# A change to a kernel

A Trainium2 kernel in raw Bass. Each change is traced through the code before it is run; then its result is given, and at the end why.

## The inputs

From the reference program:

~~~python
D_MODEL = 1024
BATCH = 1
SEQ = 512
DEPTH = 2
CHUNK = 64
Q_BLOCK = 128
EPS = 1e-6
ML_HEADS = 4
ML_HD = 256
ML_W = ML_HEADS * ML_HD
ML_CONV = 4
GLA_HEADS = 4
GLA_DK = 64
GLA_DV = 128
GLA_WK = GLA_HEADS * GLA_DK
GLA_W = GLA_HEADS * GLA_DV
GLA_RANK = 16
GLA_TAU = 16.0
DSA_HEADS = 4
DSA_HD = 128
DSA_W = DSA_HEADS * DSA_HD
IDX_HEADS = 8
IDX_DIM = 64
TOPK_MAX = 256
REL_BUCKETS = 32
REL_MAX_DIST = 128
D_MIX = ML_W + GLA_W + DSA_W
COLUMN_LAYOUT = (
    ('ml_q', ML_W), ('ml_k', ML_W), ('ml_v', ML_W), ('ml_o', ML_W), ('ml_z', ML_W),
    ('ml_i', ML_HEADS), ('ml_f', ML_HEADS),
    ('gla_q', GLA_WK), ('gla_k', GLA_WK), ('gla_v', GLA_W), ('gla_a', GLA_RANK), ('gla_r', GLA_W),
    ('dsa_q', DSA_W), ('dsa_k', DSA_W), ('dsa_v', DSA_W), ('dsa_z', DSA_W),
    ('idx_q', IDX_HEADS * IDX_DIM), ('idx_k', IDX_DIM), ('idx_w', IDX_HEADS),
)
N_IN = sum(width for _, width in COLUMN_LAYOUT)
DEPTH_2 = 1
RWKV_HEAD_DIM = 64
DECAY_LORA = 64
N_DIR = 2
def setup_inputs(seed=0):
    out = dict(first_inputs(seed))
    for name, value in second_inputs(seed + 1).items():
        if name != "x":
            out[name + "_2"] = value
    return out
def setup_inputs(seed=0):
    import zlib
    import numpy as np
    out = dict(_drawn_inputs(seed))
    spreads = {}
    factors = {'ml_conv_b': 6.492,
     'ml_b_i': 64.0,
     'ml_norm_g': 3.843,
     'gla_b_a': 8.0,
     'gla_norm_g': 6.122,
     'dsa_q_g': 8.0,
     'dsa_k_g': 8.0,
     'rel_bias': 5.349,
     'rwkv_w2_2': 22.35,
     'rwkv_a2_2': 8.0,
     'rwkv_k_k_2': 16.924,
     'rwkv_k_a_2': 3.056,
     'rwkv_ln_w_2': 15.224,
     'rwkv_ln_b_2': 64.0,
     'da_lq2_2': 3.403,
     'da_lk2_2': 6.97,
     'da_subln_w_2': 12.445,
     'norm_ple_2': 200.0,
     'da_lq1_2': 3.726,
     'da_lk1_2': 3.182,
     'norm_ffn_2': 3.507,
     'rwkv_r_k_2': 3.645}
    for name, (base, spread) in spreads.items():
        noise = np.random.default_rng([zlib.crc32(name.encode()), seed]).standard_normal(out[name].shape)
        drawn = base * np.exp(spread * noise) if base else spread * noise
        out[name] = jnp.asarray(drawn.astype(out[name].dtype))
    for name, factor in factors.items():
        out[name] = (out[name] * factor).astype(out[name].dtype)
    return out
~~~

## The kernel

This version passes the check below. Parts that the changes do not touch are left out, as marked.

~~~python
from contextlib import ExitStack, contextmanager
import math
import concourse.bass as bass
from concourse import mybir
F32 = mybir.dt.float32
F32R = mybir.dt.float32r
ALU = mybir.AluOpType
ACT = mybir.ActivationFunctionType
AX_X = mybir.AxisListType.X
P = 128
S = 512
T = S // P
D = 1024
KD = D // P
# ... lines 15 to 21 left out
NRAW = 3
NSPLIT = 2
WORK, ARENA = 30, 50
NB = 8
EPS = 1e-6
ML_H, ML_T = 4, 8
GLA_H = 4
# ... lines 29 to 56 left out
DONE = object()
# ... lines 58 to 60 left out
        self.eng, self.sem, self.n = eng, sem, 0
# ... lines 62 to 81 left out
class Side:
    def __init__(self, names, tensor=None, scalar=None, vector=None):
        self.names, self.tensor, self.scalar, self.vector = names, tensor, scalar, vector
def together(*sides):
    def run(engine):
        def program(eng, sem):
            left = [(side.tensor, side.scalar, side.vector)[engine](eng, sem) for side in sides]
            while left:
                left = [p for p in left if next(p, DONE) is not DONE]
                yield
        return program
    return Side([n for side in sides for n in side.names], run(0), run(1), run(2))
def turns(n):
    for _ in range(n):
        yield
def later(side, granules):
    def shift(program, n):
        def shifted(eng, sem):
            yield from turns(n)
# ... lines 101 to 107 stand in the diff
        jobs += unit["jobs"]
        for n in range(unit["granules"]):
            unit_of.append((u, n))
            inner = sum(1 for a, b in unit_of if b < units[a]["granules"] - 1)
            done_at.append(("jobs", len(jobs)) if n == unit["granules"] - 1 else ("inner", inner))
    assert len(unit_of) == len(weights)
    bank, before, last_in = [], [], {}
    for u in units:
        for n, _ in enumerate(u["jobs"]):
            b = u["in"][n] if "in" in u else len(bank) % u.get("banks", banks)
            before.append(last_in.get(b))
            bank.append(b)
            last_in[b] = len(bank) - 1
    total = list(weights) + list(ahead)
    to_split = len(weights) + (NSPLIT if ahead else 0)
    loaded, split = (0, 0) if begun is None else (NRAW, begun_split)
    def raw_of(g):
        return (g + (begun or 0)) % NRAW
    def split_of(g):
        return (g + (begun or 0)) % NSPLIT
    def loads_of(g):
        return 16 * ((g - loaded) // NRAW + 1)
    def of(eng, upto):
        return sum(1 for job in jobs[:upto] if job.get(eng))
    side = side or Side([], *[(lambda eng, sem: iter(())) for _ in range(3)])
    loads = norm or ()
    with stage(nc, *side.names, *(arrivals.names if arrivals else ()), "loaded", "xn_ready", "mm_ready", "tile_free", "granule_used", "act_evac", "dve_evac", "dve_own", "high_ready", "low_ready", "x_high", "late", "stored",
               "x_low", "constants_set", *[f"raw{i}_loaded" for i in range(NRAW)], *[f"arrived{k}" for k in range(len(arrive))]) as (block, sem):
# ... lines 136 to 139 left out
        def _(sp):
            for k, (dst, src) in enumerate(arrive):
# ... lines 142 to 144 left out
            for g, src in enumerate(total):
                if g < loaded or (arrive and g == 0):
                    continue
                if g - NRAW >= split:
                    sp.wait_ge(sem["low_ready"], 2 * (g - NRAW + 1 - split))
                for at, (name, value), dst, extra in late:
                    if at == g:
                        sp.wait_ge(sem[name], value)
                        sp.dma_start(dst, extra).then_inc(sem["late"], 16)
# ... lines 154 to 156 left out
            for name, value, dst, src in stores:
                sp.wait_ge(sem[name], value)
                sp.dma_start(dst, src).then_inc(sem["stored"], 16)
            if stores:
                sp.wait_ge(sem["stored"], 16 * len(stores))
            if late:
                sp.wait_ge(sem["late"], 16 * len(late))
# ... lines 164 to 167 left out
        def _(pe):
            g = 0
            beside = side.tensor(pe, sem)
            for u, unit in enumerate(units):
                for n in range(unit["granules"]):
# ... lines 173 to 184 left out
                    for at, (i, k) in enumerate(order):
# ... lines 186 to 196 left out
                        if all_first and u + n + i + k == 0:
                            pe.wait_ge(sem["x_low"], len(splits))
# ... lines 199 to 220 left out
        def _(act):
            def high(g):
                if g >= loaded:
                    act.wait_ge(sem[f"raw{raw_of(g)}_loaded"], loads_of(g))
                act.activation(m.wh[:, split_of(g), :], m.raw[:, raw_of(g), :], ACT.Copy).then_inc(sem["high_ready"], 1)
            beside = side.scalar(act, sem)
            held_at = {g - 1: program(act, sem) for g, program in held}
            if arrivals:
                lead = arrivals.scalar(act, sem)
                next(lead)
                high(0)
                next(lead)
                high(1)
                next(lead)
            for n, (x, h, l) in enumerate(splits[0:4] if scaled else ()):
                act.wait_ge(sem["xn_ready"], n + 1)
                act.activation(h, x, ACT.Copy).then_inc(sem["x_high"], 1)
            for g in range(split, 0 if arrivals else min(NSPLIT, len(weights))):
                high(g)
            if constants:
                act.wait_ge(sem["constants_set"], len(constants))
            for n, (x, h, l) in enumerate(splits):
                if scaled and n < 4:
                    continue
                if scaled:
                    act.wait_ge(sem["xn_ready"], min(n + 1, KD))
                act.activation(h, x, ACT.Copy).then_inc(sem["x_high"], 1)
            for g, (u, n) in enumerate(unit_of):
                next(beside, DONE)
                if n == units[u]["granules"] - 1:
                    for i, job in enumerate(units[u]["jobs"]):
                        if job.get("act"):
                            j = units[u]["first"] + i
                            act.wait_ge(sem["mm_ready"], j + 1)
                            job["act"](act, job["out"](m.ps[:, bank[j], :])).then_inc(sem["act_evac"], 1)
                if g in held_at:
                    next(held_at[g])
                if g + NSPLIT < to_split:
                    wait_used(act, g)
                    high(g + NSPLIT)
                if g in held_at:
                    next(held_at[g], DONE)
            for _ in beside:
                pass
        @block.gpsimd
        def _(pool):
            for dst, value in constants:
                pool.memset(dst, value).then_inc(sem["constants_set"], 1)
            for g in range(split, to_split):
                if g >= NSPLIT:
                    wait_used(pool, g - NSPLIT)
                pool.wait_ge(sem["high_ready"], g + 1 - split)
# ... lines 273 to 278 stand in the diff
            if arrivals:
                for _ in arrivals.vector(dve, sem):
                    pass
            beside = side.vector(dve, sem)
            if scaled:
                by, rstd, program = scaled
                lead = program(dve, sem)
                for n, (x, h, l) in enumerate(splits):
                    if n >= 4:
                        dve.wait_ge(sem["x_low"], n - 3)
                    dve.scalar_tensor_tensor(out=x, in0=m.xT[:, n, :], scalar=by[:, n:n + 1], in1=rstd,
                                             op0=ALU.mult, op1=ALU.mult).then_inc(sem["xn_ready"], 1)
                    if n:
                        x, h, l = splits[n - 1]
                        dve.wait_ge(sem["x_high"], n)
                        dve.tensor_tensor(l, x, h.bitcast(F32), ALU.subtract).then_inc(sem["x_low"], 1)
                    next(lead, DONE)
                x, h, l = splits[-1]
                dve.wait_ge(sem["x_high"], len(splits))
# ... lines 298 to 300 left out
            for n, (x, h, l) in enumerate(() if scaled else splits):
                dve.wait_ge(sem["x_high"], n + 1)
                dve.tensor_tensor(l, x, h.bitcast(F32), ALU.subtract).then_inc(sem["x_low"], 1)
            for u, n in unit_of:
                if n == units[u]["granules"] - 1:
                    for i, job in enumerate(units[u]["jobs"]):
                        j = units[u]["first"] + i
                        if job.get("dve"):
                            if job.get("act"):
                                dve.wait_ge(sem["act_evac"], of("act", j + 1))
# ... lines 311 to 316 stand in the diff
def feature_job(src, col, width=P, kt=4, kw=256, **evac):
    def ops(n, wh, wl):
        wh, wl = (w.rearrange("p (k n) -> p k n", n=kw)[:, :, col:col + width] for w in (wh, wl))
        return [(n * kt + k, [(wh[:, k, :], src.high(n * kt + k)), (wl[:, k, :], src.high(n * kt + k)),
                              (wh[:, k, :], src.low(n * kt + k))]) for k in range(kt)]
    return dict(ops=ops, out=(lambda ps: ps[0:width, :]), **evac)
def token_job(src, t, col=0, width=256, kt=4, kw=256, **evac):
    ts = slice(t * P, (t + 1) * P)
# ... lines 325 to 331 left out
def copy_to(dst, scale=None):
    if scale is None:
        return dict(act=lambda e, ps: e.activation(dst, ps, ACT.Copy))
    return dict(act=lambda e, ps: e.activation(dst, ps, ACT.Copy, scale=scale))
# ... lines 336 to 349 left out
def head_norms(nc, m, items, width, post, rs, eps=None):
    with stage(nc, "sq_ready", "sum_ready", "log_ready", "rstd_ready", "tile_done", "dve_own") as (block, sem):
        g = len(items[0])
        @block.scalar
        def _(act):
            for i, tiles in enumerate(items):
                if i >= 2:
                    act.wait_ge(sem["sum_ready"], i - 1)
                for n, x in enumerate(tiles):
                    act.activation(m.tmp[:, (i % 2) * 2 + n, :], x, ACT.Square).then_inc(sem["sq_ready"], 1)
            for i in range(len(items)):
                act.wait_ge(sem["sum_ready"], i + 1)
                act.activation(rs[:, i, :], m.ps[:, i % 8, :], ACT.Ln, bias=m.eps if eps is None else eps, scale=1.0 / width).then_inc(sem["log_ready"], 1)
            act.wait_ge(sem["log_ready"], len(items))
            for i in range(len(items)):
                act.activation(rs[:, i, :], rs[:, i, :], ACT.Exp, scale=-0.5).then_inc(sem["rstd_ready"], 1)
# ... lines 366 to 379 left out
def norm_side(m, name, items, width, post, squares, rs, bank, starts, ready, order):
# ... lines 381 to 394 left out
    def scalar(act, sem):
        turn = 0
        for i in range(len(items) + 1):
# ... lines 398 to 407 left out
            if i:
                act.wait_ge(sem[total], i)
                act.activation(rs[i - 1], m.ps[:, bank, :], ACT.Ln, bias=m.eps, scale=1.0 / width).then_inc(sem[log], 1)
            if i < len(items):
                for n in range(g):
                    act.activation(squares[:, (i * g + n) % 2, :], items[i][n], ACT.Square).then_inc(sem[sq], 1)
        act.wait_ge(sem[log], len(items))
        for n, i in enumerate(order):
            if n and n % 4 == 0:
                yield
            act.activation(rs[i], rs[i], ACT.Exp, scale=-0.5).then_inc(sem[rstd], 1)
# ... lines 419 to 430 left out
def split_side(name, items):
    high, low = f"{name}_high", f"{name}_low"
    def scalar(act, sem):
        turn = 0
        for turn_at, ready, x, h, l in items:
# ... lines 436 to 440 left out
            act.activation(h, x, ACT.Copy).then_inc(sem[high], 1)
# ... lines 442 to 451 left out
    return Side([high, low], lambda pe, sem: iter(()), scalar, vector)
def arrival_sides(m, name, bank, gain, xn, squares):
    done, high, low, sq, added, total, log, rstd = (f"{name}_{n}" for n in ("xn", "high", "low", "sq", "added", "sum", "log", "rstd"))
    pairs = KD // 2
    def lead_scalar(act, sem):
        def squared(k):
            act.wait_ge(sem[f"arrived{k + 1}"], 16)
            act.activation(squares[:, k, :], m.xT[:, k, :], ACT.Square).then_inc(sem[sq], 1)
        def to_high(k):
            act.wait_ge(sem[done], k + 1)
            act.activation(m.x.high(k), xn[:, k, :], ACT.Copy).then_inc(sem[high], 1)
# ... lines 463 to 475 left out
    def lead_vector(dve, sem):
        dve.wait_ge(sem["arrived0"], 16)
        def by_gain(k):
            dve.wait_ge(sem[f"arrived{k + 1}"], 16)
            dve.tensor_scalar(xn[:, k, :], m.xT[:, k, :], gain[:, k:k + 1], None, ALU.mult).then_inc(sem[done], 1)
# ... lines 481 to 492 left out
    def tensor(pe, sem):
        yield from turns(4)
        pe.wait_ge(sem["arrived9"], 16)
        pe.wait_ge(sem[added], KD - 1)
        pe.matmul(m.ps[:, bank, :], m.ones, squares[:, 0, :], start=True, stop=True).then_inc(sem[total], 1)
    def scalar(act, sem):
        yield from turns(2)
        act.wait_ge(sem[total], 1)
        act.activation(m.tmp[:, 0, :], m.ps[:, bank, :], ACT.Ln, bias=m.eps, scale=1.0 / D).then_inc(sem[log], 1)
        act.wait_ge(sem[log], 1)
        act.activation(m.tmp[:, 1, :], m.tmp[:, 0, :], ACT.Exp, scale=-0.5).then_inc(sem[rstd], 1)
    nothing = lambda eng, sem: iter(())
    return Side([], nothing, lead_scalar, lead_vector), Side([done, high, low, sq, added, total, log, rstd], tensor, scalar, nothing)
def renormalise_side(m, name, gain, xn, at, inner, jobs):
    done, high, low = (f"{name}_{n}" for n in ("again", "again_high", "again_low"))
    def scalar(act, sem):
        yield from turns(at + 3)
        for k in range(KD):
# ... lines 511 to 517 left out
            act.activation(m.x.high(k), xn[:, k, :], ACT.Copy).then_inc(sem[high], 1)
        yield
    def vector(dve, sem):
        yield from turns(at + 2)
        dve.wait_ge(sem[name + "_rstd"], 1)
        dve.wait_ge(sem[name + "_low"], KD)
# ... lines 524 to 534 left out
    return Side([done, high, low], lambda pe, sem: iter(()), scalar, vector)
def scaled_side(m, name, bank, ends, counts, gain, xn, keep=None, loads=0):
    sq, taken, pair, total, log, rstd, done, high, low = (f"{name}_{n}" for n in ("sq", "taken", "pair", "sum", "log", "rstd", "xn", "high", "low"))
    acc, two = m.rs[:, 1, :], (m.tmp[:, 2, :], m.tmp[:, 3, :])
    pairs = KD // 2
    def tensor(pe, sem):
        yield from turns(2 * ends[-1] + 4)
        pe.wait_ge(sem[taken], pairs)
        pe.matmul(m.ps[:, bank, :], m.ones, acc, start=True, stop=True).then_inc(sem[total], 1)
    def scalar(act, sem):
        turn = 0
        for u in range(pairs):
# ... lines 547 to 551 left out
            for k in range(2):
                act.wait_ge(sem["dve_evac"], counts[u] - 1 + k)
                act.activation(two[k], m.xT[:, 2 * u + k, :], ACT.Square).then_inc(sem[sq], 1)
            for k in range(2 * u, 2 * u + 2):
                act.wait_ge(sem[done], k + 1)
                act.activation(m.x.high(k), xn[:, k % 4, :], ACT.Copy).then_inc(sem[high], 1)
        yield
        act.wait_ge(sem[total], 1)
        act.activation(m.tmp[:, 0, :], m.ps[:, bank, :], ACT.Ln, bias=m.eps, scale=1.0 / D).then_inc(sem[log], 1)
        act.wait_ge(sem[log], 1)
        act.activation(m.tmp[:, 1, :] if keep is None else keep, m.tmp[:, 0, :], ACT.Exp, scale=-0.5).then_inc(sem[rstd], 1)
        yield
    def vector(dve, sem):
        turn = 0
        for u in range(pairs):
# ... lines 567 to 570 left out
            if loads and u == 0:
                dve.wait_ge(sem["late"], 16 * loads)
            if u >= 2:
                dve.wait_ge(sem[low], 2 * u - 2)
            for k in range(2 * u, 2 * u + 2):
                dve.tensor_scalar(xn[:, k % 4, :], m.xT[:, k, :], gain[:, k:k + 1], None, ALU.mult).then_inc(sem[done], 1)
            dve.wait_ge(sem[sq], 2 * u + 2)
            if u == 0:
                dve.tensor_tensor(acc, two[0], two[1], ALU.add).then_inc(sem[taken], 1)
            else:
                dve.wait_ge(sem[taken], u)
                dve.tensor_tensor(two[0], two[0], two[1], ALU.add).then_inc(sem[pair], 1)
                dve.wait_ge(sem[pair], u)
                dve.tensor_tensor(acc, acc, two[0], ALU.add).then_inc(sem[taken], 1)
            for k in range(2 * u, 2 * u + 2):
                dve.wait_ge(sem[high], k + 1)
                dve.tensor_tensor(m.x.low(k), xn[:, k % 4, :], m.x.high(k).bitcast(F32), ALU.subtract).then_inc(sem[low], 1)
        yield
        dve.wait_ge(sem[rstd], 1)
        if loads:
            dve.wait_ge(sem["late"], 16 * (loads + 1))
        yield
# ... lines 593 to 599 stand in the diff
        pe.matmul(m.ps[:, bank, :], m.ones, acc, start=True, stop=False)
        for k in range(2):
            pe.wait_ge(sem["fin_sq"], KD - 1 + k)
            ins = pe.matmul(m.ps[:, bank, :], m.ones, two[k], start=False, stop=(k == 1))
        ins.then_inc(sem["fin_sum"], 1)
    def scalar(act, sem):
        turn = 0
        for u in range(pairs):
# ... lines 608 to 626 stand in the diff
        turn = 0
        for u in range(pairs):
            while turn < ends[u]:
                yield
                turn += 1
            for f in range(2 * u, 2 * u + 2):
                dve.wait_ge(sem["sigmoid_ready"], f + 1)
                if f == 0:
                    dve.wait_ge(sem["act_evac"], act_jobs)
# ... lines 636 to 641 stand in the diff
                    dve.tensor_tensor(acc, two[0], two[1], ALU.add).then_inc(sem["fin_taken"], 1)
                else:
                    dve.wait_ge(sem["fin_taken"], u)
                    own.op(dve.tensor_tensor(two[0], two[0], two[1], ALU.add))
# ... lines 646 to 658 stand in the diff
    def conv(dve, ps, own):
        own.op(dve.tensor_scalar(acc, ps, cw[:, 48 + i:49 + i], cb[:, i:i + 1], ALU.mult, ALU.add))
        for back in range(1, 4):
            own.wait()
            c = cw[:, (3 - back) * 16 + i:(3 - back) * 16 + i + 1]
            ins = dve.scalar_tensor_tensor(out=acc[:, back:S], in0=ps[:, 0:S - back], scalar=c, in1=acc[:, back:S],
                                           op0=ALU.mult, op1=ALU.add)
            if back < 3:
# ... lines 667 to 669 left out
def distance_bias_side(m, banks, vec, loads):
    bucket, rel, flip, halves = m.bias_bucket, m.bias_rel, m.bias_flip, m.rs[0:4, 1:3, 0:320]
    def tensor(pe, sem):
        yield from turns(6)
        pe.wait_ge(sem["late"], 16 * loads)
        for a in range(2):
            ins = pe.matmul(m.ps[0:4, banks[a], 0:320], rel, bucket[:, a, :], start=True, stop=True)
        ins.then_inc(sem["vec_ready"], 1)
        yield from turns(30)
        pe.wait_ge(sem["late"], 16 * (loads + 1 + DSA_H))
        pe.wait_ge(sem["relu_ready"], (T - 1) * IDX_H)
        for h in range(DSA_H):
            if h >= 2:
                pe.wait_ge(sem["flipped"], h - 1)
            pe.matmul(m.ps[:, banks[h % 2], :], flip, m.bias_toep[:, h, :], start=True, stop=True).then_inc(sem["flip_ready"], 1)
            if h == 1:
                yield from turns(2)
    def scalar(act, sem):
        yield
        act.wait_ge(sem["late"], 16 * loads)
        yield from turns(3)
        act.wait_ge(sem["vec_ready"], 1)
        for a in range(2):
            act.activation(halves[:, a, :], m.ps[0:4, banks[a], 0:320], ACT.Copy).then_inc(sem["vec_copied"], 1)
        yield from turns(15)
        for h in range(DSA_H):
            act.wait_ge(sem["flip_ready"], h + 1)
            act.activation(m.bias_toep[:, h, :], m.ps[:, banks[h % 2], :], ACT.Copy).then_inc(sem["flipped"], 1)
# ... lines 698 to 702 left out
    for h in range(DSA_H):
        src = bass.AP(tensor=flat.tensor, offset=flat.offset + h * 640, ap=[[1, P], [1, S]])
        bounce.append((9, ("late", 16 * (loads + 1)), m.bias_toep[:, h, :], src))
    return Side(["vec_ready", "vec_copied", "flip_ready", "flipped"], tensor, scalar, lambda dve, sem: iter(())), bounce
def mlstm_rows(m):
    return (m.rows[0:ML_H, n, :] for n in range(6))
def mlstm_gates(m, bank, jobs_before_qk, dve_base=0):
# ... lines 710 to 736 left out
    def scalar(act, sem):
# ... lines 738 to 740 left out
        own.op(act.activation(lf, ab, ACT.Exp, scale=-1.0))
        own.wait()
        act.activation(lf, lf, ACT.Ln, bias=1.0).then_inc(sem["log_ready"], 1)
        yield from turns(4)
        act.wait_ge(sem["u_ready"], 1)
        own.op(act.activation(em, em, ACT.Exp, scale=-1.0))
# ... lines 747 to 762 left out
def mlstm_last(m, bank, start):
    den, em, scale = m.ps[0:ML_H, 5, :], m.rows[0:ML_H, 1, :], m.rs[0:ML_H, 2, :]
# ... lines 765 to 778 left out
    return Side(["last_own", "den_ready"], tensor, lambda act, sem: iter(()), vector)
def mlstm_side(m, after, act_jobs, dve_jobs, flips=0):
# ... lines 781 to 829 left out
    def scalar(act, sem):
        yield from turns(after)
        def numerators(h):
            act.wait_ge(sem["ml_num_done"], T * (h + 1))
            act.activation(m.yT[:, 2 * h:2 * h + 2, :], m.ps[:, 3:5, :], ACT.Copy).then_inc(sem["ml_num_copied"], 1)
        for n, (h, j) in enumerate(steps):
            act.wait_ge(sem["ml_arg_ready"], n + 1)
            a = m.tmp[:, n % 2, 0:S - j * P]
            act.activation(a, a, ACT.Exp, scale=-1.0).then_inc(sem["ml_exp_ready"], 1)
# ... lines 839 to 887 left out
def mlstm_norm(m, bank, start):
# ... lines 889 to 906 left out
    def scalar(act, sem):
        yield from turns(start)
        for h in range(ML_H):
# ... lines 910 to 912 left out
            for e in range(2):
                act.activation(m.ml_squares[:, e, :], m.yT[:, 2 * h + e, :], ACT.Square).then_inc(sem["ml_sq"], 1)
            yield from turns(2)
        act.wait_ge(sem["ml_total"], 1)
        act.activation(rstd, rstd, ACT.Ln).then_inc(sem["ml_log"], 1)
        act.wait_ge(sem["ml_log"], 1)
        act.activation(rstd, rstd, ACT.Exp, scale=-0.5).then_inc(sem["ml_rstd"], 1)
# ... lines 920 to 935 left out
def gla_side(m, banks, qkv_jobs, act_jobs):
# ... lines 937 to 943 left out
    def tensor(pe, sem):
# ... lines 945 to 950 left out
        for i in range(2):
            pe.wait_ge(sem["scaled"], 2 * i + 2)
# ... lines 953 to 979 left out
        pe.wait_ge(sem["scaled"], 4)
# ... lines 981 to 1010 left out
    def vector(dve, sem):
# ... lines 1012 to 1026 left out
        for i in range(2):
# ... lines 1028 to 1030 left out
            dve.scalar_tensor_tensor(out=q[:, i, :], in0=q[:, i, :], scalar=64 ** -0.5, in1=eq[:, i, :],
                                     op0=ALU.mult, op1=ALU.mult).then_inc(sem["scaled"], 1)
            dve.tensor_tensor(k[:, i, :], k[:, i, :], ek[:, i, :], ALU.mult).then_inc(sem["scaled"], 1)
# ... lines 1034 to 1064 left out
    def scalar(act, sem):
# ... lines 1066 to 1071 left out
        for i in range(2):
            act.activation(ek[:, i, :], ek[:, i, :], ACT.Ln, bias=1.0).then_inc(sem["gla_log_ready"], 1)
        yield
        for i in range(2):
            act.wait_ge(sem["gla_cum_ready"], i + 1)
            act.activation(ek[:, i, :], eq[:, i, :], ACT.Exp, scale=-1.0 / 16).then_inc(sem["gla_exp_ready"], 1)
            act.wait_ge(sem["gla_exp_ready"], 2 * i + 1)
            act.activation(eq[:, i, :], eq[:, i, :], ACT.Exp, scale=1.0 / 16).then_inc(sem["gla_exp_ready"], 1)
        yield
        for i in range(2):
            act.wait_ge(sem["gla_tr_ready"], i + 1)
            act.activation(ktok[:, i, :], AB[i], ACT.Copy).then_inc(sem["copied"], 1)
        yield from turns(6)
        act.wait_ge(sem["read_done"], NCH - 1)
        for h in range(GLA_H):
            act.activation(z[:, h % 2, :] if h < 2 else ek[:, h % 2, :], o[h], ACT.Square).then_inc(sem["gla_sq"], 1)
        yield
        for h in range(GLA_H):
# ... lines 1090 to 1092 left out
            act.activation(m.gla_rs[:, h, :], AB[h % 2], ACT.Ln, bias=m.eps, scale=1.0 / 128).then_inc(sem["gla_log"], 1)
        yield
        act.wait_ge(sem["gla_log"], GLA_H)
        for h in range(GLA_H):
            act.activation(m.gla_rs[:, h, :], m.gla_rs[:, h, :], ACT.Exp, scale=-0.5).then_inc(sem["gla_rstd"], 1)
# ... lines 1098 to 1102 left out
DSA_AT, GLA_AT = 12, 32
# ... lines 1104 to 1115 left out
def index_side(m, banks, turn_bank, start, base=0, constants_in=0):
# ... lines 1117 to 1119 left out
    def tensor(pe, sem):
        yield from turns(2 * start + 1)
        if constants_in:
            pe.wait_ge(sem["late"], 16 * constants_in)
# ... lines 1124 to 1136 left out
    def scalar(act, sem):
        yield from turns(start)
        for n, (t, h) in enumerate(steps):
# ... lines 1140 to 1142 left out
            act.activation(m.tmp[:, n % 4, 0:(t + 1) * P], m.ps[:, banks[n % R], 0:(t + 1) * P], ACT.Relu).then_inc(sem["relu_ready"], 1)
# ... lines 1144 to 1172 left out
def topk_side(m):
# ... lines 1174 to 1194 left out
    return Side(["topk_own"], lambda pe, sem: iter(()), lambda act, sem: iter(()), vector)
def dsa_side(m, banks):
    q, k, v, off = m.dsa_q, m.dsa_k, m.dsa_v, m.dsa_off
    sbank, tbank, obank = (m.ps[:, b, :] for b in banks)
    scale = 128 ** -0.5
# ... lines 1200 to 1267 left out
    def scalar(act, sem):
        for g in range(N + 3):
# ... lines 1270 to 1279 left out
            if 0 <= n:
# ... lines 1281 to 1285 left out
                act.activation(m.probT[:, 0:t + 1, t * P:(t + 1) * P], src, ACT.Copy).then_inc(sem["tr_copied"], 1)
# ... lines 1287 to 1309 left out
def rwkv_keys_side(m, banks, base=0):
    kk, k, v = m.rw_kk, m.rw_u[:, 4:8, :], m.rw_u[:, 8:12, :]
    two20 = 2.0 ** 20
    square = m.rw_kds
    temps, first = m.rw_first_temps, m.rw_first
    kds = (m.rw_kds[:, 0, :], m.rw_kd1)
    def vector(dve, sem):
# ... lines 1317 to 1334 left out
        for i in range(4):
            dve.wait_ge(sem["keys_sum"], i + 1)
            dve.tensor_scalar(m.tmp[:, i, :], m.ps[:, banks[i], :], 1e-24, None, ALU.max).then_inc(sem["clamped"], 1)
        yield
        for i in range(4):
            dve.wait_ge(sem["inv_ready"], i + 1)
            dve.tensor_tensor(kk[:, i, :], kk[:, i, :], m.tmp[:, i, :], ALU.mult).then_inc(sem["keys_done"], 1)
# ... lines 1342 to 1368 left out
    def scalar(act, sem):
# ... lines 1370 to 1374 left out
        for n in range(4):
            act.wait_ge(sem["lora_ready"], n + 1)
            act.activation(temps[n % 2][n // 2], m.ps[:, banks[n], :], ACT.Sigmoid,
                           bias=m.c2(("w0", "a0")[n // 2], 8)[:, 4 * (n % 2):4 * (n % 2) + 1]).then_inc(sem["first_sig_ready"], 1)
        yield from turns(3)
        for i in range(4):
            act.wait_ge(sem["kk0_ready"], i + 1)
            act.activation(square[:, i, :], kk[:, i, :], ACT.Square).then_inc(sem["keys_sq"], 1)
        yield from turns(2)
        for i in range(4):
            act.wait_ge(sem["clamped"], i + 1)
            act.activation(m.tmp[:, i, :], m.tmp[:, i, :], ACT.Ln, scale=two20).then_inc(sem["keys_log"], 1)
        act.wait_ge(sem["keys_log"], 4)
        for i in range(4):
            act.activation(m.tmp[:, i, :], m.tmp[:, i, :], ACT.Exp, scale=-0.5, bias=m.ten_ln2).then_inc(sem["inv_ready"], 1)
# ... lines 1390 to 1434 left out
class Way:
    def __init__(self, m, d):
        self.d, self.bank = d, 4 * d
# ... lines 1438 to 1459 left out
    def MbT_bet(self, p, hh, t):
        first = (8 * self.d + 4) * S + 256 * hh + 64 * turn_of(t)
        apart = (8 * self.d + 6) * S + P * t + 64 * hh - first
# ... lines 1463 to 1485 left out
def rwkv_stage(nc, m, ahead):
# ... lines 1487 to 1494 left out
    with stage(nc, "dve_own", "pool_own", "lora_ready", "turn_ready", "sig_ready", "gs_ready", "s_ready", "yi_ready", "yi_taken",
# ... lines 1496 to 1505 left out
        def _(pe):
# ... lines 1507 to 1589 left out
            def beside(i, slot):
# ... lines 1591 to 1710 left out
        def _(act):
            def sigmoids(i, x):
                for w, src in zip(ways, (m.ps[:, 2, :], m.ps[:, 7, :])):
                    act.wait_ge(sem["lora_ready"], 4 * (i - 1) + 2 * x + w.d + 1)
                    act.activation((w.sg, w.a)[x], src, ACT.Sigmoid,
                                   bias=m.c2(("w0", "a0")[x], 8)[:, 4 * w.d + i:4 * w.d + i + 1]).then_inc(sem["sig_ready"], 1)
# ... lines 1717 to 1739 left out
            def beside(i, slot):
# ... lines 1741 to 1849 left out
        def _(dve):
# ... lines 1851 to 1876 left out
            def beside(i, slot):
# ... lines 1878 to 1883 left out
                late = {(0, 1): (2, 0), (0, 2): (2, 1), (0, 4): (2, 2), (0, 7): (2, 3), (1, 0): (3, 0), (1, 7): (3, 1), (1, 8): (3, 2),
# ... lines 1885 to 1951 left out
def rwkv_finish_side(m, bank):
# ... lines 1953 to 2001 left out
    def scalar(act, sem):
# ... lines 2003 to 2005 left out
        for i in range(4):
            act.wait_ge(sem["d_ready"], i + 1)
            act.activation(work[:, i, :], y[:, i, :], ACT.Square).then_inc(sem["y_sq"], 1)
        yield
        for i in range(4):
            act.wait_ge(sem["var_ready"], i + 1)
            act.activation(m.tmp[:, i, :], m.ps[:, bank + i, :], ACT.Ln, scale=1.0 / 64, bias=m.gn_eps).then_inc(sem["var_log"], 1)
        act.wait_ge(sem["var_log"], 4)
        for i in range(4):
            act.activation(m.tmp[:, i, :], m.tmp[:, i, :], ACT.Exp, scale=-0.5).then_inc(sem["y_rstd"], 1)
# ... lines 2016 to 2064 left out
def diff_side(m, banks, qk_jobs):
    q, k, v = m.da_q, m.da_k, m.da_v
    scale = 64 ** -0.5
    nlam, gain = m.cols[:, 13:14], m.cols[:, 27:28]
# ... lines 2069 to 2074 left out
    def tensor(pe, sem):
        yield from turns(2 * ROPE_AT + 1)
        pe.wait_ge(sem["act_evac"], qk_jobs)
        pe.wait_ge(sem["late"], 48)
# ... lines 2079 to 2091 left out
        for g in range(END):
# ... lines 2093 to 2110 left out
            if n >= 0 and steps[n][1] == T - 1:
                pe.wait_ge(sem["head_sq"], steps[n][0] + 1)
                pe.matmul(obank, m.ones, m.tmp[:, 2, :], start=True, stop=True).then_inc(sem["head_sum"], 1)
# ... lines 2114 to 2122 left out
    def scalar(act, sem):
        yield from turns(ROPE_AT + 1)
        act.wait_ge(sem["lam_sum"], 1)
        act.activation(m.cols[:, 10:12], tbank[:, 0:2], ACT.Exp).then_inc(sem["lam_exp"], 1)
        yield from turns(DIFF_AT - ROPE_AT - 1)
        for g in range(END):
# ... lines 2129 to 2137 left out
            if 0 <= n < N:
# ... lines 2139 to 2142 left out
                act.activation(m.probT[:, :, t * P:(t + 1) * P], by_tile(tbank), ACT.Copy).then_inc(sem["tr_copied"], 1)
            n = g - 3
            if 0 <= n < N and steps[n][1] == T - 1:
                h = steps[n][0]
                act.wait_ge(sem["o_taken"], h + 1)
                act.activation(m.tmp[:, 2, :], m.da_y[:, h, :], ACT.Square).then_inc(sem["head_sq"], 1)
            n = g - 4
            if n >= 0 and steps[n][1] == T - 1:
                h = steps[n][0]
                act.wait_ge(sem["head_sum"], h + 1)
                act.activation(m.da_rstd[h], obank, ACT.Ln, bias=m.sub_eps, scale=1.0 / 128).then_inc(sem["head_log"], 1)
                act.wait_ge(sem["head_log"], h + 1)
                act.activation(m.da_rstd[h], m.da_rstd[h], ACT.Exp, scale=-0.5).then_inc(sem["head_rstd"], 1)
# ... lines 2156 to 2242 left out
def build(nc, w_first, w_second, small1, small2, consts, rel, xT, pT, vec_scratch, out, tap=None):
    m = Memory()
    STAGES[0] = 0
    with ExitStack() as ctx:
        def sb(name, shape):
            return ctx.enter_context(nc.sbuf_tensor(name, shape, F32))
        m.xT = sb("xT_sb", [P, KD, S])
# ... lines 2250 to 2256 left out
        two = "p (g a) n -> p g (a n)"
# ... lines 2258 to 2269 left out
        m.tmp = sb("tmp", [P, 4, S])
        rs_at = nc.sbuf_base
        rs = sb("rs", [P, 3, S])
        m.rs = rs
        m.cols = sb("cols", [P, 32])
# ... lines 2275 to 2277 left out
        m.eps, m.gn_eps, m.sub_eps, m.ten_ln2 = (scal[:, n:n + 1] for n in range(4))
        m.ps = ctx.enter_context(nc.psum_tensor("ps", [P, 8, S], F32))
# ... lines 2280 to 2358 left out
        def first_products(layer):
            units = features(m.x, lambda i: m.idx_q[:, i, :], 4, copy_to)
# ... lines 2361 to 2368 left out
            weights = w1(layer, 34, 2) + w1(layer, 36, 1)[0:1] + w1(layer, 8, 2) + w1(layer, 0, 8) + w1(layer, 10, 2)
# ... lines 2370 to 2379 left out
        def second_and_next(layer, begun, after, weights_after, gain, xn, loads, side_after, keep=None, ahead=()):
# ... lines 2381 to 2413 left out
            if keep is None:
                late = [(at, ("low_ready", 2), *loads[0]), (end - 8, ("gla_out", GLA_H), *loads[1])]
            else:
                late = [(at, ("low_ready", 2), *loads[0]), (end - 8, ("gla_out", GLA_H), *loads[1]), (end + 4, ("mm_ready", jobs + KD), *loads[2])]
# ... lines 2418 to 2421 left out
            product_stage(nc, m, second_weights(layer) + weights_after, both + after, banks=4, begun=begun, late=late, ahead=ahead,
                          side=together(mlstm_last(m, 6, start=DSA_AT), topk_side(m), dsa_norms(m, 7, start=2, q_jobs=0),
# ... lines 2424 to 2440 left out
        units, weights = first_products(0)
        arrivals, first_sum = arrival_sides(m, "next", 7, m.c1("norm_g", 8), m.normed, arena[:, 0:8, :])
        again = renormalise_side(m, "next", m.c1("norm_g", 8), m.normed, 0, 2, 4)
        product_stage(nc, m, weights, units, side=together(first_sum, again, distances, first_sides(constants_in=len(bias_in)),
                                    mlstm_side(m, granules(units), count(units, "act"), count(units, "dve"), flips=DSA_H)), banks=4, ahead=second_weights(0)[:NRAW],
                      norm=[small_in[0][1]], arrive=[small_in[0][0]] + [(m.xT[:, k, :], xT[k, :, :]) for k in range(KD)] + ones, arrivals=arrivals, constants=scalars,
                      late=[(3, ("low_ready", 2), *load) for load in bias_in] + bounce)
        begun = len(weights)
        for layer in range(DEPTH - 1):
            units, weights = first_products(layer + 1)
            begun = second_and_next(layer, begun, units, weights, m.c1("norm_g", 8), m.normed, small_in[layer + 1], first_sides,
                                    ahead=second_weights(layer + 1)[:NRAW])
# ... lines 2453 to 2477 left out
        cols = features(m.x, lambda i: arena[:, i, :], 8, copy_to) + tokens(m.x, m.da_v, 1)
# ... lines 2479 to 2484 left out
        outs = features(m.merged, lambda i: m.xT[:, i, :], 8, add_to)
# ... lines 2486 to 2491 left out
        to_ffn = scaled_side(m, "ffn", 7, [outs_at + 2 * n + 1 for n in range(4)], [gated_jobs - KD + 2 * n + 2 for n in range(4)],
                             m.c2("norm_ffn", 8), arena[:, 38:42, :])
        rstd = m.tmp[:, 1, :]
# ... lines 2495 to 2505 left out
        for half in range(2):
            ups = features(m.x, lambda i: i, 16, relu2)
            downs = [unit(feature_job(m.hidden, 0, kt=8, kw=P, **add_to(m.xT[:, f, :]))) for f in range(KD)]
            downs[0]["needs"] = lambda tile, first=gated_jobs + half * (16 + KD): ("dve_evac", first + tile + 1)
# ... lines 2510 to 2512 left out
        ffn_end, ffn_jobs = start + granules(ffn), gated_jobs + count(ffn, "dve")
        downs_at = ffn_end - 2 * KD
        to_ple = scaled_side(m, "ple", 7, [downs_at + 4 * n + 3 for n in range(4)], [ffn_jobs - KD + 2 * n + 2 for n in range(4)],
                             m.c2("norm_ple", 8), arena[:, 44:48, :])
        to_pp = split_side("pp", [(downs_at + 1, [("late", 80), ("dve_evac", ffn_jobs - KD)], m.p[:, k, :], m.pp.high(k), m.pp.low(k)) for k in range(2)])
        def scaled_to(dst):
            return dict(dve=lambda e, ps, own: e.tensor_tensor(dst, ps, rstd, ALU.mult))
        projected = [unit(*[feature_job(m.pp, P * j, kt=2, kw=512, **copy_to(m.embedding[:, f + j, :])) for j in range(4)], granules=1) for f in (0, 4)]
        projected[0]["needs"] = lambda tile: ("pp_low", tile + 1)
# ... lines 2522 to 2532 stand in the diff
        early = arena[:, 38:42, :]
        beside, finish = rwkv_finish_side(m, 4)
# ... lines 2535 to 2541 stand in the diff
    a = {n: np.asarray(v) for n, v in inputs.items()}
    f32 = np.float32
    def columns(w, cols):
        out = np.zeros((D, 256), f32)
        for at, lo, hi in cols:
            out[:, at:at + hi - lo] = w[:, lo:hi]
        return out.reshape(KD, P, 256).transpose(1, 0, 2).reshape(P, SLOT)
    def wide(w, lo):
        both = w[:, lo:lo + 512].reshape(KD, P, 512).transpose(1, 0, 2).reshape(P, 2 * SLOT)
# ... lines 2551 to 2563 left out
    for layer in range(DEPTH):
# ... lines 2565 to 2571 left out
        packed = np.zeros((D, P), f32)
        for at, name, n in ((0, "ik", 64), (64, "f", 4), (68, "ga", 16), (84, "iw", 8), (96, "i", 4)):
            packed[:, at:at + n] = w[:, o[name]:o[name] + n]
        packed = packed.reshape(KD, P, P).transpose(1, 0, 2).reshape(P, GRAN)
# ... lines 2576 to 2629 left out
def constants():
# ... lines 2631 to 2684 left out
~~~

## The check

Each version is built for the chip and then run in the instruction-level simulator with its race detector on. The run must end, and the outputs must be finite and agree with the reference within bounds. A version can fail by a data race, a semaphore race, a deadlock, NaN or inf, wrong values, a read of memory that it has not written, or a refusal by the build. The simulator fills memory that was never written with NaN and refuses most reads of bytes that still belong to an earlier tile.

## Change 1, to the kernel above

~~~diff
--- before.py
+++ after.py
@@ -101,7 +101,7 @@
             yield from program(eng, sem)
         return shifted
     return Side(side.names, shift(side.tensor, 2 * granules), shift(side.scalar, granules), shift(side.vector, granules))
-def product_stage(nc, m, weights, units, splits=(), all_first=False, side=None, banks=NB, norm=None, begun=None, begun_split=NSPLIT, ahead=(), late=(), held=(), stores=(), scaled=None, arrive=(), arrivals=None, constants=()):
+def product_stage(nc, m, weights, units, splits=(), all_first=False, side=None, banks=NB, norm=None, begun=None, begun_split=NSPLIT, ahead=(), late=(), held=(), stores=(), scaled=None, arrive=(), arrivals=None, constants=(), last_pool=None):
     jobs, done_at, unit_of = [], [], []
     for u, unit in enumerate(units):
         unit["first"] = len(jobs)
@@ -273,6 +273,8 @@
                 for part in (slice(0, GRAN // 2), slice(GRAN // 2, GRAN)):
                     pool.tensor_tensor(m.wl[:, split_of(g), part], m.raw[:, raw_of(g), part], m.wh[:, split_of(g), part].bitcast(F32),
                                        ALU.subtract).then_inc(sem["low_ready"], 1)
+            if last_pool:
+                last_pool(pool, sem)
         @block.vector
         def _(dve):
             own = Chain(dve, sem["dve_own"])
@@ -311,6 +313,8 @@
                             else:
                                 dve.wait_ge(sem["mm_ready"], j + 1)
                             job["dve"](dve, job["out"](m.ps[:, bank[j], :]), own).then_inc(sem["dve_evac"], 1)
+                        if units[u].get("between") and i == 0:
+                            next(beside, DONE)
                 next(beside, DONE)
             for _ in beside:
                 pass
@@ -593,7 +597,7 @@
     return Side([sq, taken, pair, total, log, rstd, done, high, low], tensor, scalar, vector)
 def embed_side(m, bank, ends, counts, act_jobs, gain, dst):
     acc, two = m.rs[:, 1, :], (m.tmp[:, 2, :], m.tmp[:, 3, :])
-    pairs = KD // 2
+    pairs, apart = KD // 2, (0, 1)
     def tensor(pe, sem):
         yield from turns(2 * ends[-1] + 2)
         pe.wait_ge(sem["fin_taken"], pairs - 1)
@@ -608,19 +612,33 @@
             while turn < ends[u] + 1:
                 yield
                 turn += 1
-            for k in range(2):
+            def sigmoid(k):
                 act.wait_ge(sem["dve_evac"], counts[u] - 1 + k)
                 f = 2 * u + k
                 act.activation(m.gates[:, f, :], m.gates[:, f, :], ACT.Sigmoid).then_inc(sem["sigmoid_ready"], 1)
+            def square(k):
+                act.wait_ge(sem["embedded"], 2 * u + k + 1)
+                act.activation(two[k], m.xT[:, 2 * u + k, :], ACT.Square).then_inc(sem["fin_sq"], 1)
+            sigmoid(0)
+            if u == pairs - 1:
+                act.wait_ge(sem["fin_taken"], u)
+                square(0)
+                sigmoid(1)
+                act.activation(m.cols[:, 0:1], m.eps, ACT.Sqrt).then_inc(sem["table_in"], 1)
+                square(1)
+                continue
+            sigmoid(1)
             if u:
                 act.wait_ge(sem["fin_taken"], u)
-            for k in range(2):
-                act.wait_ge(sem["embedded"], 2 * u + k + 1)
-                act.activation(two[k], m.xT[:, 2 * u + k, :], ACT.Square).then_inc(sem["fin_sq"], 1)
+            square(0)
+            square(1)
+            for k in range(2 * u, 2 * u + 2):
+                if k in apart:
+                    act.activation(dst[:, k, :], m.xT[:, k, :], ACT.Copy, scale=gain[:, k:k + 1]).then_inc(sem["gained"], 1)
         act.wait_ge(sem["fin_sum"], 1)
-        act.activation(m.tmp[:, 0, :], m.ps[:, bank, :], ACT.Ln, bias=m.eps, scale=1.0 / D).then_inc(sem["fin_log"], 1)
-        act.wait_ge(sem["fin_log"], 1)
-        act.activation(m.rs[:, 2, :], m.tmp[:, 0, :], ACT.Exp, scale=-0.5).then_inc(sem["fin_rstd"], 1)
+        act.activation(m.tmp[:, 0, :], m.ps[:, bank, :], ACT.Sqrt, bias=m.eps, scale=1.0 / D).then_inc(sem["fin_root"], 1)
+        act.wait_ge(sem["fin_rstd"], 1)
+        act.activation(m.rs[:, 2, :], m.ps[:, bank, :], ACT.Copy).then_inc(sem["fin_copied"], 1)
         yield
     def vector(dve, sem):
         own = Chain(dve, sem["embed_own"])
@@ -636,6 +654,8 @@
                 own.op(dve.tensor_tensor(m.gates[:, f, :], m.gates[:, f, :], m.embedding[:, f, :], ALU.mult))
                 own.wait()
                 dve.tensor_tensor(m.xT[:, f, :], m.xT[:, f, :], m.gates[:, f, :], ALU.add).then_inc(sem["embedded"], 1)
+                if f == KD - 2:
+                    yield
             if u < pairs - 1:
                 dve.wait_ge(sem["fin_sq"], 2 * u + 2)
                 if u == 0:
@@ -646,13 +666,21 @@
                     own.wait()
                     dve.tensor_tensor(acc, acc, two[0], ALU.add).then_inc(sem["fin_taken"], 1)
         dve.wait_ge(sem["embedded"], KD)
+        dve.wait_ge(sem["fin_root"], 1)
+        dve.reciprocal(m.ps[:, bank, :], m.tmp[:, 0, :]).then_inc(sem["fin_rstd"], 1)
         dve.wait_ge(sem["fin_rstd"], 1)
         for k in range(KD):
-            dve.scalar_tensor_tensor(out=dst[:, k, :], in0=m.xT[:, k, :], scalar=gain[:, k:k + 1], in1=m.rs[:, 2, :],
-                                     op0=ALU.mult, op1=ALU.mult).then_inc(sem["final"], 1)
-        yield
-    return Side(["fin_taken", "fin_sq", "fin_sum", "fin_log", "fin_rstd", "sigmoid_ready", "embedded", "embed_own", "final"],
-                tensor, scalar, vector)
+            if k not in apart:
+                dve.scalar_tensor_tensor(out=dst[:, k, :], in0=m.xT[:, k, :], scalar=gain[:, k:k + 1], in1=m.ps[:, bank, :],
+                                         op0=ALU.mult, op1=ALU.mult).then_inc(sem["final"], 1)
+        yield
+    def gpsimd(pool, sem):
+        pool.wait_ge(sem["gained"], len(apart))
+        pool.wait_ge(sem["fin_copied"], 1)
+        for k in apart:
+            pool.tensor_tensor(dst[:, k, :], dst[:, k, :], m.rs[:, 2, :], ALU.mult).then_inc(sem["final_apart"], 1)
+    return Side(["fin_taken", "fin_sq", "fin_sum", "fin_root", "fin_rstd", "fin_copied", "table_in", "gained", "sigmoid_ready", "embedded", "embed_own",
+                 "final", "final_apart"], tensor, scalar, vector), gpsimd
 def conv_silu(m, i):
     cw, cb = m.c1("conv_w", 64), m.c1("conv_b", 16)
     acc = m.ml_qk[:, i, :]
@@ -2522,11 +2550,12 @@
         ple = features(m.x, lambda i: m.gates[:, i, :], 8, scaled_to)
         ple[0]["needs"] = lambda tile: ("ple_low", tile + 1)
         ple[0]["by_tile"] = True
+        ple[3]["between"] = True
         for u in ffn + projected + ple:
             u["banks"] = 7
         ple_at = ffn_end + granules(projected)
         dst = arena[:, 8:16, :]
-        to_out = embed_side(m, 7, [ple_at + 2 * n + 1 for n in range(4)], [ffn_jobs + 2 * n + 2 for n in range(4)],
+        to_out, finish_out = embed_side(m, 7, [ple_at + 2 * n + 1 for n in range(4)], [ffn_jobs + 2 * n + 2 for n in range(4)],
                             count(mixing + ffn + projected, "act"), m.c2("norm_final", 8), dst)
         late = [(3, ("low_ready", 2), *load) for load in rope_in]
         late += [(start + 2, ("mm_ready", branches_done), m.p[:, i, :], pT[i, :, :]) for i in range(2)]
@@ -2535,7 +2564,11 @@
         product_stage(nc, m, w2(8, 22) + w2(30, 8) + w2(46, 8) + w2(38, 8) + w2(54, 8) + w2(66, 1) + w2(62, 4),
                       mixing + ffn + projected + ple, banks=4, late=late, begun=AHEAD_AT, begun_split=1,
                       splits=[(early[:, k % 4, :], m.x.high(k), m.x.low(k)) for k in range(KD)], scaled=(m.c2("norm_mix", 8), m.rstd_mix, finish),
-                      stores=[("final", k + 1, out[k, :, :], dst[:, k, :]) for k in range(KD)],
+                      stores=[("final", 1, out[2, :, :], dst[:, 2, :]), ("final", 2, out[3, :, :], dst[:, 3, :]),
+                              ("final_apart", 1, out[0, :, :], dst[:, 0, :]), ("final", 3, out[4, :, :], dst[:, 4, :]),
+                              ("final", 4, out[5, :, :], dst[:, 5, :]), ("final_apart", 2, out[1, :, :], dst[:, 1, :]),
+                              ("final", 5, out[6, :, :], dst[:, 6, :]), ("final", 6, out[7, :, :], dst[:, 7, :])],
+                      last_pool=finish_out,
                       side=together(beside, diff_side(m, (4, 5, 6, 7), qk_jobs=8), to_ffn, to_ple, to_pp, to_out))
 def lay_out(inputs):
     import numpy as np
~~~

### Trace

1. The hunks in order.
 - `product_stage` gains `last_pool`, called on the Pool queue after its split loop.
 - The DVE job loop gains one `next(beside, DONE)` after job 0 of a unit marked `between`.
 - `embed_side` gains `apart = (0, 1)`. Its scalar program is split into `sigmoid(k)` and `square(k)`. It adds a one-column Sqrt into `m.cols[:, 0:1]` (`table_in`) and two gain copies into `dst` (`gained`). Ln/Exp become Sqrt (`fin_root`) and a Copy from PSUM (`fin_copied`).
 - The vector program yields after f = 6, writes a reciprocal into `m.ps[:, bank, :]` (`fin_rstd`), and runs six final products, not eight.
 - A `gpsimd` program makes the other two products (`final_apart`).
 - `build` marks `ple[3]`, unpacks `finish_out` and reorders `stores`. The `embed_side` bank is 7.

2. Semaphore names. The new names `fin_root`, `fin_copied`, `table_in`, `gained` and `final_apart` are all in the returned list, which `together` passes to `stage`. `fin_log` leaves both the list and its uses. `table_in` is incremented once and never waited on in the printed code, which blocks nothing.

3. Does the extra turn land on the right call? `ends[3] = ple_at + 7`. The DVE calls `next(beside)` once per granule, so embed's work for u = 3 starts on call number `ple_at + 8`. Before the change that was the call closing the last granule, index `ple_at + 7`. Now, in that granule, job 0 of `ple[3]` is evacuated and the between-call is number `ple_at + 8`. It runs f = 6 and stops at `if f == KD - 2: yield`. Job 1 is evacuated and the ordinary call runs f = 7. The counts agree.

4. Can f = 6 deadlock against the activation queue? DVE waits for `sigmoid_ready` 7 before evacuating the last job. `sigmoid(0)` at u = 3 waits for `dve_evac >= counts[3] - 1`, that is `ffn_jobs + 7`, which job 0 has already supplied. The activation program reaches u = 3 after `ends[3] + 1` yields, hence in `for _ in beside`, after its granule loop. `square(0)` then waits for `embedded` 7, given by f = 6. `sigmoid(1)` waits for `ffn_jobs + 8`, given by the last evacuation, which DVE issues without any further wait on ACT. `square(1)` waits for `embedded` 8. No cycle appears.

5. Are `two[0]` and the sums still ordered? At u = 0 both squares are made and DVE adds them (`fin_taken` 1). At u = 2, `fin_sq` reaches 6, and DVE's last add gives `fin_taken` 3. At u = 3, `act.wait_ge(sem["fin_taken"], u)` needs 3 before `square(0)` overwrites `two[0]`. PE waits for `fin_taken` 3, then `fin_sq` 7 and 8. The values match KD - 1 + k, so the rewrite is covered.

6. Gain copies. At u = 0, `square(0)` and `square(1)` wait for `embedded` 1 and 2, so `m.xT` tiles 0 and 1 are final when `dst` 0 and 1 are written. These are arena slots 8 and 9, written six granules earlier than before. Where `m.gates`, `m.embedding` and `m.hidden` live is in omitted lines. Any earlier reader in the downs precedes the ple matmuls on PE, whose results gate `dve_evac`. A tile still live during ple would matter, but the printed lines show none there.

7. Pool product. `pool.wait_ge(sem["gained"], 2)` and `fin_copied` 1 precede reads of `dst` and `m.rs[:, 2, :]`. All three operands are SBUF fp32, legal on GpSimd. Its granule loop is over by then, and it waits on nothing that waits on its products except the stores.

8. Stores. DVE's `final` counts 1..6 belong to k = 2..7 in order, and the stores use exactly k = 2, 3, 4, 5, 6, 7 with 1..6. `final_apart` 1 and 2 go with k = 0 and 1. All eight rows are written and `stored` still expects 128.

9. Numbers. `Sqrt(sum / D + eps)` followed by a reciprocal equals the old `Exp(-0.5 * Ln(...))`, up to table error. The input is positive, so no NaN follows. The scratch Sqrt writes column 0 of `m.cols`; printed users take columns 10:12, 13:14 and 27:28. The remaining users are left out.

10. Bank 7, write side. PE's three matmuls end with `fin_sum`. ACT waits for it and reads the bank for Sqrt into `m.tmp[:, 0, :]`. DVE waits for `fin_root` 1 before `dve.reciprocal(m.ps[:, bank, :], m.tmp[:, 0, :])`. So the write follows PE's write and ACT's first read. A VectorE fp32 write to PSUM is legal, and each final product has just one PSUM tensor input. The ple jobs use seven banks, 0 to 6, so they stay out of bank 7.

11. Bank 7, read side. What happens after `fin_rstd` becomes 1? Two engines wait for the same value:
 `act.wait_ge(sem["fin_rstd"], 1)` then `act.activation(m.rs[:, 2, :], m.ps[:, bank, :], ACT.Copy)`;
 `dve.wait_ge(sem["fin_rstd"], 1)` then six `scalar_tensor_tensor` with `in1=m.ps[:, bank, :]`.
 Both read all 128 partitions and all 512 columns of bank 7. `fin_copied` is waited on only by Pool; DVE has no wait on it. ACT has no wait on `final`. One increment releases both reads, with nothing to separate them.

12. Are two reads harmless? The Trainium skill's PSUM page says no: ScalarE and VectorE may not be in the same bank and quadrant at once. Its measurements include the read-with-read pairing, raising `PSUM_COLLISION` and returning wrong data to the readers. Its rule is to guard PSUM by bank and quadrant. Before the change, the broadcast factor was in SBUF `m.rs[:, 2, :]`, and DVE read it there after ACT had finished with the bank. The change removes that separation. Across six DVE products of 512 columns each, the ACT copy overlaps the first on ordinary timing.

13. Weighing. The turn arithmetic, sigmoid order, store counts and Pool waits hold. Slots 8 and 9 and column 0 of `m.cols` rest on omitted lines and support no finding. The fault shown by printed lines is the unordered ACT and DVE access to bank 7 after `fin_rstd`; both sides are reads, so a detector that only pairs writes would let it through. The forecast is a PSUM bank conflict, with a pass a close second.

Verdict before the run: it fails with a data race (chance of passing: 46 in 100).

### Result

The version failed with a data race.

~~~text
PsumBankConflict: PSUM bank conflict (core 0): Activation READ(ps) and the earlier DVE READ(ps) both use PSUM bank 7, partitions 0-31, and nothing orders them: the earlier instruction is DVE instruction #1823 and engine Activation is only synchronized with DVE instructions through #1817.
Prior Instruction I-22412 : DVE TensorScalarPtr out=[dt.float32@arena_set+7680:[[25600, 128], [1, 512]]] in=[dt.float32@xT_sb_set+3584:[[4096, 128], [1, 512]], dt.float32@small_set+98:[[1639, 128], [1, 1]], dt.float32@ps_set+3584:[[4096, 128], [1, 512]]] op0=AluOpType.mult reverse0=False op1=AluOpType.mult reverse1=False apply_transpose=False is_tensor_scalar_addr=False is_scalar_tensor_tensor=True is_tensor_tensor_scan=False negate_second_output=False  update:S[final_5]++1
Current Instruction I-20949 : ACT Activation wait:S[fin_rstd_5]>=1 out=[dt.float32@rs_set+1024:[[1536, 128], [1, 512]]] in=[dt.float32@ps_set+3584:[[4096, 128], [1, 512]], 0, 1, 0] func=ActivationFunctionType.Copy  update:S[fin_copied_5]++1
~~~

## Trying a fix

Steps 11 and 12 found it. DVE #1823, writing `dst` 7 (7680 = 15 * 512), is the sixth product; #1817 is the `reciprocal`. ACT's copy I-20949 waits only for `fin_rstd`. DVE must wait for `fin_copied`, which keeps the products reading PSUM.

~~~diff
--- before.py
+++ after.py
@@ -670,4 +670,5 @@
         dve.reciprocal(m.ps[:, bank, :], m.tmp[:, 0, :]).then_inc(sem["fin_rstd"], 1)
         dve.wait_ge(sem["fin_rstd"], 1)
+        dve.wait_ge(sem["fin_copied"], 1)
         for k in range(KD):
             if k not in apart:
~~~

ACT's copy increments `fin_copied` on completion, so all six DVE reads of bank 7 now follow it. The copy needs only `fin_rstd`, already given by the reciprocal, so no cycle arises, and the one increment serves both DVE and Pool. The remaining risk is a fault hidden so far: `m.cols[:, 0:1]` or arena slots 8 and 9 may still be live in left-out lines. A pass is likely. Chance of passing: 87 in 100.

The patched version passed the check.

The patched version passed in the simulator, which bears out the missing wait; it was not run on a chip. The patch cures the fault. "DVE must wait for `fin_copied`" is too strong: ACT could instead wait for `final` 6 before its copy, at the price of holding Pool's two products back. No run tested the other hunks alone.

## Why change 1 failed

The deciding rule, stated in the message and on the Trainium skill's PSUM page, is that two engines may not be in one bank and quadrant unordered, reads included. Before the change, DVE's products took the factor from SBUF, so ACT alone read the bank after the matmuls.

On a chip the run would go wrong if the reads overlapped: the page measured the collision error and wrong data for such a pair. This kernel was not run on a chip.

The trace in hindsight. The forecast of failure was right, though held at nearly even odds. Step 11 decided it, and step 12 tied it to the read-with-read rule.

Step 13's doubt, that "a detector that only pairs writes would let it through", did not apply to this check: the message reports READ against READ.

Step 6 rested on left-out lines for the tenants of arena slots 8 and 9, and step 9 for column 0 of `m.cols`. The patched version keeps both, and its pass settles those doubts for the simulator.

To carry over. When a change puts a shared operand into a PSUM bank, list every engine that reads or writes that bank, and check that waits, direct or through other instructions, order each two accesses by different engines that share a quadrant of it, even when both only read.
